# A change to a kernel

A Trainium2 kernel in raw Bass. Each change is traced through the code before it is run; then its result is given, and at the end why.

## The inputs

From the reference program:

~~~python
D_MODEL = 1024
BATCH = 1
SEQ = 256
DEPTH = 1
N_META = 16
POOL_WINDOWS = (2, 4, 8, 16)
N_POOL_GROUPS = 4
POOL_WIDTH = D_MODEL
POOL_GROUP_DIM = POOL_WIDTH // N_POOL_GROUPS
DN_HEADS = 8
DN_HEAD_DIM = 128
DN_WIDTH = DN_HEADS * DN_HEAD_DIM
CONV_WIDTH = 4
CHUNK = 64
N_EXPERT_GROUPS = 4
EXPERTS_PER_GROUP = 8
N_EXPERTS = N_EXPERT_GROUPS * EXPERTS_PER_GROUP
TOP_K_IN_GROUP = 2
D_FF_EXPERT = 512
NORM_EPS = 1e-6
PROJ_SPLITS = [POOL_WIDTH, POOL_WIDTH + 3 * DN_WIDTH, POOL_WIDTH + 4 * DN_WIDTH,
               POOL_WIDTH + 4 * DN_WIDTH + DN_HEADS, POOL_WIDTH + 4 * DN_WIDTH + 2 * DN_HEADS,
               POOL_WIDTH + 4 * DN_WIDTH + 2 * DN_HEADS + D_MODEL]
PROJ_COLS = POOL_WIDTH + 4 * DN_WIDTH + 2 * DN_HEADS + 2 * D_MODEL
kernel_name = "hybrid_pool_gdn_hiermoe_block"
~~~

The reference program's inputs, by name, type and shape:

~~~text
x: float32 [1, 256, 1024]
meta_tokens: float32 [16, 1024]
norm_mix_w: float32 [1, 1024]
w_in: float32 [1, 1024, 7184]
conv_w: float32 [1, 4, 3072]
pool_w: float32 [1, 4, 256, 256]
pool_scale: float32 [1, 1024]
a_log: float32 [1, 8]
dt_bias: float32 [1, 8]
dn_norm_w: float32 [1, 128]
w_out: float32 [1, 1024, 1024]
norm_ffn_w: float32 [1, 1024]
router_group_w: float32 [1, 1024, 4]
router_group_b: float32 [1, 4]
router_expert_w: float32 [1, 1024, 32]
router_expert_b: float32 [1, 32]
expert_w_gate: float32 [1, 4, 8, 1024, 512]
expert_w_up: float32 [1, 4, 8, 1024, 512]
expert_w_down: float32 [1, 4, 8, 512, 1024]
norm_final_w: float32 [1024]
~~~

## The kernel

This version passes the check below. Parts that the changes do not touch are left out, as marked.

~~~python
from contextlib import ExitStack
import numpy as np
import concourse.bass as bass
from concourse import mybir
F32 = mybir.dt.float32
F32R = mybir.dt.float32r
I32 = mybir.dt.int32
U32 = mybir.dt.uint32
ALU = mybir.AluOpType
ACT = mybir.ActivationFunctionType
AX = mybir.AxisListType
P = 128
D = 1024
KT = D // P
META = 16
SEQ = 256
TT = SEQ // P
L = META + SEQ
HEADS = 8
CH = 96
PAD = 16
LP = PAD + L
NC_ = LP // CH
REAL = PAD + META
TAPS = 4
LEVELS = [2, 4, 8, 16, 32, 64]
NL = len(LEVELS)
GROUPS = 4
PER_GROUP = 8
EXPERTS = GROUPS * PER_GROUP
FF = 512
EPS = 1e-6
NEG = -1e30
COL = {"P": 0, "q": 1024, "k": 2048, "v": 3072, "z": 4096, "gA": 5136, "gB": 6160}
COL_AB = 5120
WIN_SLOTS = 3
HI_SLOTS = 2
CHUNK = 4096
SLOTS = 64
SPLIT = 3
PASSES = -(-SEQ // SLOTS)
DESK = 6192
CONSTS = {n: i + 1 for i, n in enumerate(["ident", "ones", "eps", "abz", "masks", "mups", "kqv_zero"])}
RINGS = 3
PAIRS = EXPERTS // 2
QUADS = EXPERTS // 4
PARTS = 4
ROOMS = 2
WIDE = 4 * SLOTS
KQV = 4
ROW_CONV, ROW_MIX, ROW_POOL, ROW_DN, ROWS = 0, 96, 104, 112, 113
def plan_rounds():
    order = []
    tile = 0
    for r in range(HEADS + 3):
        kinds = [(t, r) for t in "kqv"] if r < HEADS else []
        j = r - 3
        if j >= 0:
            kinds = [("z", j), ("gB", j)] + kinds
            if j >= 2:
                kinds += [("P", j), ("P", j + 1)] if j % 2 == 0 else [("gA", j - 1), ("gA", j)]
        kinds += {0: [("P", 0), ("P", 1)], 1: [("gA", 0)], 2: [("gA", 1)]}.get(r, [])
        fill = []
        for t, j2 in kinds:
            fill += [("proj", tile, t, j2, k) for k in range(KT)]
            fill += [("take", tile, t, j2)]
            if r == 0 and t in "kq":
                fill += [("decay" if t == "k" else "dexp", j2)]
            if t == "v":
                fill += [("silu", x, j2) for x in "kqv"]
            tile += 1
        lists = [fill]
        if 0 <= r - 1 < HEADS:
            h = r - 1
            exps = [("dexp", h + 1)] if h + 1 < HEADS else []
            lists.append([("norm", h)] + exps + [("gram", h), ("turn", h)] + [(s, h, lv) for lv in range(SPLIT) for s in ("lx", "ly")])
        if 0 <= r - 2 < HEADS:
            h = r - 2
            lists.append([(s, h, lv) for lv in range(SPLIT, NL) for s in ("lx", "ly")] + [("solve", h)])
        if 0 <= r - 3 < HEADS:
            h = r - 3
            lists.append([("s0", h), ("sa", h, 1), ("sb", h, 1), ("sa", h, 2), ("sb", h, 2), ("onorm", h), ("out", h)])
        at = [((i + 1) / len(lst), n, i) for n, lst in enumerate(lists) for i in range(len(lst))]
        order += [lists[n][i] for _, n, i in sorted(at)]
        if j >= 0 and j % 2 == 1:
            order += [("mix", j)]
        if r + 1 < HEADS:
            order += [("decay", r + 1)]
    return order
ORDER = plan_rounds()
PSUM_OF = {
# ... lines 92 to 109 left out
WHERE, USES = plan_banks()
TILES = [(s[2], s[3]) for s in ORDER if s[0] == "take"]
OT_ORDER = []
# ... lines 113 to 117 left out
OT_AT = {k: n + 1 for n, k in enumerate(OT_ORDER)}
TILE_OF = {t: n for n, t in enumerate(TILES)}
def uses(n, k, slots):
    return (n - k + slots - 1) // slots
def build_block(nc, x, meta_tokens, norm_mix_w, w_in, conv_w, pool_w, pool_scale, a_log, dt_bias, dn_norm_w,
# ... lines 123 to 125 left out
    with ctx:
        def sb(name, shape, dt=F32):
            return ctx.enter_context(nc.sbuf_tensor(name, shape, dt))
        def sem(name):
            return ctx.enter_context(nc.semaphore(name))
        class Named:
            def __init__(self):
                self.made = {}
            def __call__(self, name):
                if name not in self.made:
                    self.made[name] = sem("s_" + name)
                return self.made[name]
        S = Named()
        with nc.sbuf_tensor("ring", [P, 9, CHUNK], F32) as ring:
# ... lines 140 to 144 left out
        def take(n, rows=P):
            at[0] += n
            assert at[0] <= room.shape[1], at[0]
            return room[0:rows, at[0] - n:at[0]]
        def take_rounded(n):
            at[1] += n
            return rounded[:, at[1] - n:at[1]]
# ... lines 152 to 162 left out
        DT = take(KQV * LP, CH).rearrange("p (h c t) -> p h c t", h=KQV, c=NC_)
# ... lines 164 to 166 left out
        def chunks(n, rows=CH):
            return take(n * NC_, rows).rearrange("p (c t) -> p c t", c=NC_)
        def two_chunks():
            return take(2 * LP, CH).rearrange("p (b c t) -> p b c t", b=2, c=NC_)
# ... lines 171 to 178 left out
        def aliased(name, shape, dt=F32):
            with nc.sbuf_tensor(name, shape, dt) as t:
                pass
            return t
        late = aliased("late", [P, TT * D])
        xlo = sb("xlo", [P, TT, D], F32R)
        xn = late[:].rearrange("p (i d) -> p i d", i=TT)
# ... lines 186 to 193 left out
        def lay(shape, rows=P):
            n = int(np.prod(shape))
            desk_at[0] += n
            assert desk_at[0] <= DESK, desk_at[0]
            v = desk[0:rows, desk_at[0] - n:desk_at[0]]
            names = "abcd"[:len(shape)]
            return v if len(shape) == 1 else v.rearrange(f"p ({' '.join(names)}) -> p {' '.join(names)}", **dict(zip(names[1:], shape[1:])))
# ... lines 201 to 215 left out
        ysb = aliased("ysb", [P, D])
        ylo = sb("ylo", [P, D], F32R)
        yhi = sb("yhi", [P, D], F32R)
        hres = aliased("hres", [P, TT, D])
        xhi = sb("xhi", [P, TT, D], F32R)
        wfin = sb("wfin", [P, D])
# ... lines 222 to 224 left out
        eps = sb("eps", [P, 1])
# ... lines 226 to 236 left out
        def plane(i, rows=CH, n=24):
            return small[0:rows, i, 0:n]
        def plane3(i, rows=CH):
            return small[0:rows, i, 0:24].rearrange("p (c h) -> p c h", c=NC_)
        X_, AX_, E_, LN_, RL_, SP_, G_, EB_, BETA_, NBETA_, GAM_, EGAM_, CD_, KD_, GL_, SKB_ = range(16)
        MS_, RS_, OSS_, ORS_ = 16, 17, 18, 20
        banks = ctx.enter_context(nc.psum_tensor("banks", [P, 8, 512], F32))
        pb = [banks[:, i, :] for i in range(8)]
# ... lines 245 to 248 left out
        def lay_bench(shape):
            n = int(np.prod(shape))
            desk_at[0] += n
            assert desk_at[0] <= bench.shape[1], desk_at[0]
            v = bench[:, desk_at[0] - n:desk_at[0]]
            names = "abcd"[:len(shape)]
            return v if len(shape) == 1 else v.rearrange(f"p ({' '.join(names)}) -> p {' '.join(names)}", **dict(zip(names[1:], shape[1:])))
# ... lines 256 to 262 left out
        wslot = lay_bench([2])
# ... lines 264 to 266 left out
        rs = sb("rs", [P, TT, 24])
# ... lines 268 to 271 left out
        before = sb("before", [P, P])
        most = sb("most", [P, 8])
        mosti = sb("mosti", [P, 1], I32)
        w_in_v = w_in[0].rearrange("(k p) n -> p k n", p=P)
        gate_v = expert_w_gate[0].rearrange("g e (p k) f -> (g e) p (k f)", p=P)
        up_v = expert_w_up[0].rearrange("g e (p k) f -> (g e) p (k f)", p=P)
        down_v = expert_w_down[0].rearrange("g e (s p j) d -> (g e) p s (j d)", s=2, p=P)
        def filled(eng, key):
            b, n = WHERE[key]
            eng.wait_ge(full[b], n + 1)
            return pb[b]
        def taken(eng, key):
            b, n = WHERE[key]
            eng.wait_ge(free[b], n + 1)
        def fills(ins, key):
            ins.then_inc(full[WHERE[key][0]], 1)
        def takes(ins, key):
            ins.then_inc(free[WHERE[key][0]], 1)
        def bank(pe, key):
            b, n = WHERE[key]
            if n >= 1:
                pe.wait_ge(free[b], n)
            return pb[b]
        LIST = {"k": 0, "q": 1, "v": 2}
        def overflow(eng, one_pass):
            eng.wait_ge(S("most"), 1)
            count = eng.value_load(mosti[0:1, 0:1], min_val=0, max_val=SEQ)
            with eng.If(count > SLOTS):
                with eng.Fori(1, PASSES) as ps:
                    one_pass(ps)
        block = ctx.enter_context(nc.Block())
        @block.sync
        def _(sp):
            sp.dma_start(prm[ROW_CONV:ROW_CONV + 96, :], conv_w[0].rearrange("j (c p) -> (j c) p", p=P)).then_inc(S("params_land"), 16)
            for row, a in ((ROW_MIX, norm_mix_w), (ROW_POOL, pool_scale), (ROW_DN, dn_norm_w)):
                n = a.shape[1] // P
                sp.dma_start(prm[row:row + n, :], a[0].rearrange("(c p) -> c p", p=P)).then_inc(S("params_land"), 16)
            sp.dma_start(wab[:, :, :], w_in_v[:, :, COL_AB:COL_AB + 16]).then_inc(S("params_land"), 16)
            sp.dma_start(gain[:], norm_ffn_w[0].rearrange("(p k) -> p k", k=KT)).then_inc(S("gain_land"), 16)
            for i, a in ((0, a_log), (1, dt_bias)):
                sp.dma_start(bc8[:, i, :], a[0:1, :].to_broadcast([CH, 8])).then_inc(S("params_land"), 16)
            def load_tile(n):
                t, j = TILES[n]
                if n >= WIN_SLOTS:
                    sp.wait_ge(S("wlo"), n - WIN_SLOTS + 1)
                c = COL[t] + j * P
                sp.dma_start(win[:, n % WIN_SLOTS], w_in_v[:, :, c:c + P]).then_inc(win_land[n % WIN_SLOTS], 16)
                if t == "P" and j % 2 == 0:
                    g = j // 2
                    if g >= 2:
                        filled(sp, ("m1", 2 * g - 3))
                    sp.dma_start(poolw[:, g % 2], pool_w[0, g].rearrange("(a p) c -> p a c", p=P)).then_inc(S(f"poolw_land{g % 2}"), 16)
            for n in range(WIN_SLOTS):
                load_tile(n)
            def load_chunk(e, c):
                dst = ring[:, 3 * (e % RINGS) + c, :]
                if c == 2:
                    dst = dst.rearrange("p (s m) -> p s m", s=2)
                sp.dma_start(dst, (gate_v, up_v, down_v)[c][e]).then_inc(S(f"w_land{3 * (e % RINGS) + c}"), 16)
            for c in range(3):
                load_chunk(0, c)
            sp.dma_start(wfin[:], norm_final_w[None, :].to_broadcast([P, D])).then_inc(S("wf_land"), 16)
            for n in range(WIN_SLOTS, len(TILES)):
                load_tile(n)
            for k in range(KT):
                n = len(TILES) + k
                if k < WIN_SLOTS:
                    sp.wait_ge(S("wlo"), n - WIN_SLOTS + 1)
                else:
                    sp.wait_ge(S("wout_used"), k - WIN_SLOTS + 1)
                sp.dma_start(wout[:, n % WIN_SLOTS, :], w_out[0, k * P:(k + 1) * P, :]).then_inc(win_land[n % WIN_SLOTS], 16)
            filled(sp, ("m1", HEADS - 1))
            sp.dma_start(routw[:, :, 0:GROUPS], router_group_w[0].rearrange("(p k) n -> p k n", p=P)).then_inc(S("rout_land"), 16)
            sp.dma_start(routw[:, :, GROUPS:36], router_expert_w[0].rearrange("(p k) n -> p k n", p=P)).then_inc(S("rout_land"), 16)
            sp.dma_start(rbias[:, 0:GROUPS], router_group_b[0:1, :].to_broadcast([P, GROUPS])).then_inc(S("rout_land"), 16)
            sp.dma_start(rbias[:, GROUPS:36], router_expert_b[0:1, :].to_broadcast([P, EXPERTS])).then_inc(S("rout_land"), 16)
            sp.wait_ge(S("outproj"), 1)
            def one_pass(ps):
                base = EXPERTS * ps
                again = not isinstance(ps, int)
                for e in range(EXPERTS):
                    for c, used in enumerate(("gate", "up", "y")):
                        if e >= RINGS:
                            sp.wait_ge(S(used), base + (e - RINGS + 1))
                        elif again:
                            sp.wait_ge(S(used), base)
                        if again or e:
                            load_chunk(e, c)
            one_pass(0)
            overflow(sp, one_pass)
            for i in range(TT):
                sp.wait_ge(S("final"), i + 1)
                sp.dma_start(out[0, i * P:(i + 1) * P, :], xn[:, i, :]).then_inc(S("stored"), 16)
            sp.wait_ge(S("stored"), TT * 16)
        @block.scalar
        def _(act):
            for i in range(TT):
                act.dma_start(hres[:, i, :], x[0, i * P:(i + 1) * P, :]).then_inc(S(f"x_land{i}"), 16)
            act.dma_start(hn[0:META, 2, :], meta_tokens).then_inc(S("meta_land"), 16)
            def warm(f, n):
                act.wait_ge(S("consts"), CONSTS["eps"])
                nc.scalar.activation(small[:, MS_, 8 + n:9 + n], eps[:], f).then_inc(S("warm"), 1)
            warm(ACT.Sqrt, 0)
            act.wait_ge(S("meta_land"), 16)
            junk = merged[:].rearrange("p k t -> p (k t)")[:, 0:D]
            for i in range(3):
# ... lines 378 to 380 left out
                if i:
                    act.wait_ge(S("ms"), i)
                nc.scalar.activation(junk[0:rows], hn[0:META, 2, :] if i == 2 else hres[:, i, :], ACT.Square,
                                     scale=1.0 / 32.0, accum_out=small[0:rows, MS_, i:i + 1]).then_inc(S("ms"), 1)
            act.wait_ge(S("ms"), 3)
            act.wait_ge(S("consts"), CONSTS["eps"])
            nc.scalar.activation(small[:, MS_, 4:6], small[:, MS_, 0:2], ACT.Sqrt, bias=eps[:]).then_inc(S("rms"), 1)
            nc.scalar.activation(small[0:META, MS_, 6:7], small[0:META, MS_, 2:3], ACT.Sqrt, bias=eps[0:META]).then_inc(S("rms"), 1)
            act.wait_ge(S("params_land"), 7 * 16)
            nc.scalar.activation(wabhi[:], wab[:], ACT.Copy).then_inc(S("wabhi"), 1)
            def round_tile(n):
                act.wait_ge(win_land[n % WIN_SLOTS], 16 * (n // WIN_SLOTS + 1))
                nc.scalar.activation(whi[:, n % HI_SLOTS], win[:, n % WIN_SLOTS].rearrange("p k c -> p (k c)"), ACT.Copy).then_inc(S("whi"), 1)
# ... lines 394 to 440 left out
            def copy(dst, key, n, rows=CH, **kw):
                p = filled(act, key)
                takes(nc.scalar.activation(dst, p[0:rows, 0:NC_ * n].rearrange("p (c t) -> p c t", c=NC_), ACT.Copy, **kw), key)
# ... lines 444 to 533 left out
            for i in range(TT):
                act.wait_ge(S("xn"), i + 1)
                nc.scalar.activation(xhi[:, i, :], xn[:, i, :], ACT.Copy).then_inc(S("xhi"), 1)
            for i in range(TT):
                act.wait_ge(S("rexp_in"), i + 1)
                nc.scalar.activation(rs[:, i, 8:12], rt[:, i, 0, 0:GROUPS], ACT.Exp, bias=rs[:, i, 2:3],
                                     accum_out=rs[:, i, 3:4]).then_inc(S("rexp"), 1)
                nc.scalar.activation(rs[:, i, 4:5], rs[:, i, 5:6], ACT.Exp).then_inc(S("rexp"), 1)
            def one_pass(ps):
                base = EXPERTS * ps
                again = not isinstance(ps, int)
                for e in range(EXPERTS):
                    n = e + base
                    pair, g = e // 2, e % 2
                    first = e == 0 and not again
                    act.wait_ge(S("gate"), n + 1)
                    if not first:
                        act.wait_ge(S("hmid"), n)
                    nc.scalar.activation(sgate[:], pb[1][:, 0:FF // 2], ACT.Silu).then_inc(S("sgate"), 1)
                    act.wait_ge(S("hTp"), n + 1)
                    if not first:
                        act.wait_ge(S("y"), n)
                    nc.scalar.activation(hT[:].rearrange("p a b -> p (a b)"), pb[1][:, FF // 2:FF], ACT.Copy).then_inc(S("hT"), 1)
                    act.wait_ge(S("y"), n + 1)
                    if g == 0 and not first:
                        act.wait_ge(S("given"), pair + PAIRS * ps)
                    for half in range(2):
                        nc.scalar.activation(ysb[g * SLOTS:(g + 1) * SLOTS, half * 512:(half + 1) * 512],
                                             pb[3][half * 64:half * 64 + SLOTS, :], ACT.Copy).then_inc(S("ysb"), 1)
                    if g == 1:
                        act.wait_ge(S("ysb"), 2 * n + 2)
                        act.wait_ge(S("give"), PAIRS * ps + (pair + 1))
                        nc.scalar.activation(yhi[:], ysb[:], ACT.Copy, scale=wslot[:, 0:1]).then_inc(S("yhi"), 1)
            one_pass(0)
            overflow(act, one_pass)
            warm(ACT.Sqrt, 3)
            act.wait_ge(S("experts_done"), 1)
            for i in range(TT):
                if i:
                    act.wait_ge(S("ms"), 3 + TT + i)
                nc.scalar.activation(hres[:, 0, :], banks[:, 4 + 2 * i:6 + 2 * i, :].rearrange("p b c -> p (b c)"), ACT.Square, scale=1.0 / 32.0,
                                     accum_out=rs[:, i, 12:13]).then_inc(S("ms"), 1)
            for i in range(TT):
                act.wait_ge(S("ms"), 3 + TT + i + 1)
                nc.scalar.activation(rs[:, i, 23:24], rs[:, i, 12:13], ACT.Sqrt, bias=eps[:]).then_inc(S("rms"), 1)
        @block.gpsimd
        def _(pool):
            done = [0]
            def chain(ins):
                done[0] += 1
                ins.then_inc(S("pool_chain"), 1)
                pool.wait_ge(S("pool_chain"), done[0])
# ... lines 586 to 589 left out
            nc.gpsimd.memset(ones[:], 1.0).then_inc(S("consts"), 1)
            nc.gpsimd.memset(eps[:], EPS).then_inc(S("consts"), 1)
            nc.gpsimd.memset(abT[:, 0:PAD], 0.0).then_inc(S("consts"), 1)
            chain(nc.gpsimd.memset(uincl[:], 1.0))
# ... lines 594 to 625 left out
            def mask_blocks(h, lv):
                nc.gpsimd.tensor_tensor(OTb[:, h % 2, lv % 2], ATb[:, h % 2], mup[:, 1 + lv:2 + lv, :].to_broadcast([CH, NC_, CH]), ALU.mult).then_inc(S("OT"), 1)
            def lo_tile(n):
                pool.wait_ge(S("whi"), n + 1)
                w = win[:, n % WIN_SLOTS].rearrange("p k c -> p (k c)")
                nc.gpsimd.tensor_tensor(wlo[:, n % HI_SLOTS], w, whi[:, n % HI_SLOTS].bitcast(F32), ALU.subtract).then_inc(S("wlo"), 1)
# ... lines 632 to 687 left out
        @block.vector
        def _(dve):
            V = nc.vector
            counts = {"dve_chain": 0, "dve_chain_over": 0, "dve_chain_last": 0}
            which = ["dve_chain"]
            def chain(ins):
                counts[which[0]] += 1
                ins.then_inc(S(which[0]), 1)
                dve.wait_ge(S(which[0]), counts[which[0]])
            dve.wait_ge(S("rms"), 2)
            chain(V.reciprocal(small[:, RS_, 0:2], small[:, MS_, 4:6]))
            chain(V.reciprocal(small[0:META, RS_, 2:3], small[0:META, MS_, 6:7]))
            for i in range(3):
                rows = META if i == 2 else P
                src = hn[0:META, 2, :] if i == 2 else hres[:, i, :]
                V.tensor_scalar(hn[0:rows, i, :], src, small[0:rows, RS_, i:i + 1], None, ALU.mult).then_inc(S("hn"), 1)
            dve.wait_ge(S("prmp"), 1)
            V.tensor_copy(prmT[:], pb[7][:, 0:ROWS]).then_inc(S("prmT"), 1)
            dve.wait_ge(S("prmT"), 1)
            chain(V.tensor_scalar(halfs[:], prmT[:, ROW_POOL:ROWS], 0.5, None, ALU.mult))
            dve.wait_ge(S("wabhi"), 1)
            V.tensor_tensor(wablo[:], wab[:], wabhi[:].bitcast(F32), ALU.subtract).then_inc(S("wablo"), 1)
            for k in range(KT):
                dve.wait_ge(S("uhi"), k + 1)
                V.scalar_tensor_tensor(ulo[:, k, :], pb[k % 4][:, 0:L], prmT[:, ROW_MIX + k:ROW_MIX + k + 1], uhi[:, k, :].bitcast(F32),
                                       ALU.mult, ALU.subtract).then_inc(S("ulo"), 1)
            dve.wait_ge(S("abt"), 1)
            dve.wait_ge(S("params_land"), 7 * 16)
# ... lines 716 to 734 left out
            def c3(ap, n=CH):
                return ap.rearrange("p (c t) -> p c t", c=NC_)
            def per_token(i, h, n):
                return plane3(i)[:, :, h:h + 1].to_broadcast([CH, NC_, n])
            def spread(mask, n=CH):
                return mask.rearrange("p (o t) -> p o t", o=1).to_broadcast([CH, NC_, n])
# ... lines 741 to 892 left out
            def both(f):
                for i in range(TT):
                    counts["dve_chain"] += 1
                    f(i).then_inc(S("dve_chain"), 1)
                dve.wait_ge(S("dve_chain"), counts["dve_chain"])
# ... lines 898 to 931 left out
            def one_pass(ps):
                again = not isinstance(ps, int)
                experts, pairs, parts = EXPERTS * ps, PAIRS * ps, QUADS * PARTS * ps
                def slots_of(q):
                    if again or q:
                        dve.wait_ge(S("gathered"), parts + q * PARTS)
                    for t in range(TT):
                        for g in range(4):
                            ins = V.tensor_scalar(hot[:, t, g * SLOTS:(g + 1) * SLOTS], iota_c[:], plan[:, 4 * q + g, t:t + 1], None, ALU.is_equal)
                    ins.then_inc(S("hot"), 1)
                def bring(q, part):
                    n = q * PARTS + part
                    dve.wait_ge(S("gathered"), parts + (n + 1))
                    if part == 0 and (again or q >= ROOMS):
                        dve.wait_ge(S("up"), experts + (4 * q - 4))
                    per = KT // PARTS
                    gains = gain[:, per * part:per * (part + 1)].rearrange("p (k o) -> p k o", o=1)
                    V.tensor_tensor(xgT[:, q % ROOMS, per * part:per * (part + 1), :],
                                    pb[part if q == 0 and not again else 0][:].rearrange("p (k s) -> p k s", k=per),
                                    gains.to_broadcast([P, per, WIDE]), ALU.mult).then_inc(S("xgT"), 1)
                def lower(i):
                    dve.wait_ge(S("yhi"), pairs + (i + 1))
                    V.scalar_tensor_tensor(ylo[:], ysb[:], wslot[:, 0:1], yhi[:].bitcast(F32), ALU.mult, ALU.subtract).then_inc(S("ylo"), 1)
                if again:
                    for i in range(TT):
                        V.tensor_scalar(plan[:, :, i], plan[:, :, i], -float(SLOTS), None, ALU.add).then_inc(S("fewer"), 1)
                    dve.wait_ge(S("fewer"), TT * ps)
                slots_of(0)
                for part in range(PARTS):
                    bring(0, part)
                for e in range(EXPERTS):
                    q, j, i, g = e // 4, e % 4, e // 2, e % 2
                    if g == 0 and i:
                        lower(i - 1)
                    if j == 0 and q + 1 < QUADS:
                        slots_of(q + 1)
                    dve.wait_ge(S("sgate"), experts + (e + 1))
                    dve.wait_ge(S("up"), experts + (e + 1))
                    if again or e:
                        dve.wait_ge(S("hTp"), experts + e)
                    V.tensor_tensor(hmid[:], pb[2][:, 0:FF // 2].rearrange("s (p j) -> s j p", j=2),
                                    sgate[:].rearrange("s (p j) -> s j p", j=2), ALU.mult).then_inc(S("hmid"), 1)
                    if g == 0:
                        if again or i:
                            dve.wait_ge(S("givep"), pairs + i)
                        for t in range(TT):
                            for f in range(2):
                                ins = V.tensor_scalar(hotw[:, t, f, :], iota_c[:], plan[:, e + f, t:t + 1], plan[:, e + f, TT + t:TT + t + 1], ALU.is_equal, ALU.mult)
                        ins.then_inc(S("hotw"), 1)
                    if q + 1 < QUADS:
                        bring(q + 1, j)
                    if g == 1:
                        dve.wait_ge(S("givep"), pairs + (i + 1))
                        if again or i:
                            dve.wait_ge(S("given"), pairs + i)
                        V.tensor_reduce(wslot[:, 0:1], pb[2][:, FF // 2:FF // 2 + TT * P], AX.X, ALU.add).then_inc(S("wslot"), 1)
                        V.tensor_scalar(give[:], pb[2][:, FF // 2:FF // 2 + TT * P], 0.0, None, ALU.is_gt).then_inc(S("give"), 1)
                        dve.wait_ge(S("wslot"), pairs + (i + 1))
                lower(PAIRS - 1)
            one_pass(0)
            which[0] = "dve_chain_over"
            overflow(dve, one_pass)
            which[0] = "dve_chain_last"
            for i in range(TT):
                dve.wait_ge(S("rms"), 2 + TT + i + 1)
                chain(V.reciprocal(rs[:, i, 21:22], rs[:, i, 23:24]))
                dve.wait_ge(S("wf_land"), 16)
                V.scalar_tensor_tensor(xn[:, i, :], banks[:, 4 + 2 * i:6 + 2 * i, :].rearrange("p b c -> p (b c)"), rs[:, i, 21:22], wfin[:],
                                       ALU.mult, ALU.mult).then_inc(S("final"), 1)
        @block.tensor
        def _(pe):
            T = nc.tensor
# ... lines 1004 to 1013 left out
            def parts(o, hi, lo, k, lo_at):
                for n, (a, b) in enumerate(((hi, uhi), (hi, ulo), (lo, uhi))):
                    ins = T.matmul(o, a, b[:, k, lo_at:L], start=(k == 0 and n == 0), stop=(k == KT - 1 and n == 2))
                return ins
# ... lines 1018 to 1022 left out
            def project(n, t, k):
                if k == 0:
                    pe.wait_ge(S("wlo"), n + 1)
                    bank(pe, ("proj", n))
                p = pb[WHERE[("proj", n)][0]]
                lo = 0 if t in "kqvP" else META
                ins = parts(p[:, 0:L - lo], whi[:, n % HI_SLOTS, k * P:(k + 1) * P], wlo[:, n % HI_SLOTS, k * P:(k + 1) * P], k, lo)
                if k == KT - 1:
                    fills(ins, ("proj", n))
# ... lines 1032 to 1044 left out
            def per_chunk(key, rows, width, product):
                p = bank(pe, key)
                for c in range(NC_):
                    ins = product(p[0:rows, c * width:(c + 1) * width], c)
                fills(ins, key)
# ... lines 1050 to 1072 left out
                    def part(i, c):
                        return kqv[:, h % KQV, i, c * CH:(c + 1) * CH]
# ... lines 1075 to 1181 left out
            T.matmul(pb[3][:, 192:224], ones[:], rt[:, 0, 8, :], start=True, stop=False)
            T.matmul(pb[3][:, 192:224], ones[:], rt[:, 1, 8, :], start=False, stop=True).then_inc(S("pos"), 1)
            def one_pass(ps):
                again = not isinstance(ps, int)
                experts, pairs, parts = EXPERTS * ps, PAIRS * ps, QUADS * PARTS * ps
                def gather(q, part):
                    n = q * PARTS + part
                    pe.wait_ge(S("hot"), QUADS * ps + (q + 1))
                    if again or q:
                        pe.wait_ge(S("xgT"), parts + n)
                    else:
                        pe.wait_ge(S("xlo"), TT)
                        pe.wait_ge(S("most"), 1)
                    p = pb[0 if again or q else part]
                    per = KT // PARTS
                    for k in range(per):
                        ch = (part * per + k) * P
                        for t in range(TT):
                            for x in (xhi, xlo):
                                ins = T.matmul(p[:, k * WIDE:(k + 1) * WIDE], x[:, t, ch:ch + P], hot[:, t, :],
                                               start=(t == 0 and x is xhi), stop=(t == TT - 1 and x is xlo))
                    ins.then_inc(S("gathered"), 1)
                def landed(e, c):
                    loads = [ps * uses(EXPERTS, k, RINGS) for k in range(RINGS)][e % RINGS]
                    pe.wait_ge(S(f"w_land{3 * (e % RINGS) + c}"), 16 * (loads + (e // RINGS + 1)))
                def gate_up(e):
                    q, j, i, g = e // 4, e % 4, e // 2, e % 2
                    first = e == 0 and not again
                    pe.wait_ge(S("xgT"), parts + PARTS * (q + 1))
                    for c, name in ((0, "gate"), (1, "up")):
                        landed(e, c)
                        if not first:
                            pe.wait_ge(S("hmid"), experts + e)
                            if c == 0:
                                pe.wait_ge(S("hT"), experts + e)
                            elif g == 0:
                                pe.wait_ge(S("give"), pairs + i)
                        w = ring[:, 3 * (e % RINGS) + c, :].rearrange("p (k f) -> p k f", k=KT)
                        for kt in range(KT):
                            for half in range(2):
                                ins = T.matmul(pb[1 + c][half * 64:half * 64 + SLOTS, 0:256], xgT[:, q % ROOMS, kt, j * SLOTS:(j + 1) * SLOTS],
                                               w[:, kt, half * 256:(half + 1) * 256], start=(kt == 0), stop=(kt == KT - 1), skip_group_check=True)
                        ins.then_inc(S(name), 1)
                def spread(i):
                    pe.wait_ge(S("ylo"), pairs + (i + 1))
                    pe.wait_ge(S("give"), pairs + (i + 1))
                    for t in range(TT):
                        for half in range(2):
                            for y in (yhi, ylo):
                                ins = T.matmul(pb[4 + 2 * t + half], give[:, t * P:(t + 1) * P], y[:, half * 512:(half + 1) * 512],
                                               start=False, stop=True, skip_group_check=True)
                    ins.then_inc(S("given"), 1)
                def down(e):
                    i, g = e // 2, e % 2
                    pe.wait_ge(S("hmid"), experts + (e + 1))
                    for b in range(2):
                        ins = T.transpose(pb[1][:, FF // 2 + b * P:FF // 2 + (b + 1) * P], hmid[:, b, :], ident[:])
                    ins.then_inc(S("hTp"), 1)
                    if g == 1:
                        pe.wait_ge(S("hotw"), pairs + (i + 1))
                        for t in range(TT):
                            ins = T.transpose(pb[2][:, FF // 2 + t * P:FF // 2 + (t + 1) * P], hotw[:, t].rearrange("p g s -> p (g s)"), ident[:])
                        ins.then_inc(S("givep"), 1)
                    pe.wait_ge(S("hT"), experts + (e + 1))
                    landed(e, 2)
                    if again or e:
                        pe.wait_ge(S("ysb"), 2 * experts + 2 * e)
                    w = ring[:, 3 * (e % RINGS) + 2, :].rearrange("p (s j d) -> p s j d", s=2, j=2)
                    for f in range(4):
                        side, b = f // 2, f % 2
                        for half in range(2):
                            ins = T.matmul(pb[3][half * 64:half * 64 + SLOTS, :], hT[:, b, side * 64:side * 64 + SLOTS],
                                           w[:, side, b, half * 512:(half + 1) * 512], start=(f == 0), stop=(f == 3), skip_group_check=True)
                    ins.then_inc(S("y"), 1)
# ... lines 1256 to 1262 left out
                    if q + 1 < QUADS:
                        gather(q + 1, j)
                    down(e)
                spread(PAIRS - 1)
                pe.wait_ge(S("given"), pairs + PAIRS)
            one_pass(0)
            overflow(pe, one_pass)
            pe.sem_inc(S("experts_done"), 1)
_INS = ["x", "meta_tokens", "norm_mix_w", "w_in", "conv_w", "pool_w", "pool_scale", "a_log", "dt_bias", "dn_norm_w",
        "w_out", "norm_ffn_w", "router_group_w", "router_group_b", "router_expert_w", "router_expert_b",
        "expert_w_gate", "expert_w_up", "expert_w_down", "norm_final_w"]
_OUTS = [((1, SEQ, D), "float32")]
def kernel(**inputs):
# ... lines 1276 to 1281 left out
    for name in _INS:
        a = _np.ascontiguousarray(inputs[name])
        arrays[f"in_{name}_dram"] = a
        args.append(nc.dram_tensor(f"in_{name}_dram", a.shape, _mybir.dt.from_np(a.dtype), kind="ExternalInput").ap())
    for i, (shape, dtype) in enumerate(_OUTS):
        dt = _mybir.dt.from_np(_np.dtype(dtype))
        args.append(nc.dram_tensor(f"out_{i}_dram", shape, dt, kind="ExternalOutput").ap())
# ... lines 1289 to 1293 left out
~~~

## The check

Each version is built for the chip and then run in the instruction-level simulator with its race detector on. The run must end, and the outputs must be finite and agree with the reference within bounds. A version can fail by a data race, a semaphore race, a deadlock, NaN or inf, wrong values, a read of memory that it has not written, or a refusal by the build. The simulator fills memory that was never written with NaN and refuses most reads of bytes that still belong to an earlier tile.

## Change 1, to the kernel above

~~~diff
--- before.py
+++ after.py
@@ -47,6 +47,8 @@
 PARTS = 4
 ROOMS = 2
 WIDE = 4 * SLOTS
+LOOK = EXPERTS - 8
+YS = 2 * EXPERTS - 1
 KQV = 4
 ROW_CONV, ROW_MIX, ROW_POOL, ROW_DN, ROWS = 0, 96, 104, 112, 113
 def plan_rounds():
@@ -293,12 +295,16 @@
                 pe.wait_ge(free[b], n)
             return pb[b]
         LIST = {"k": 0, "q": 1, "v": 2}
-        def overflow(eng, one_pass):
+        def fullest(eng):
             eng.wait_ge(S("most"), 1)
-            count = eng.value_load(mosti[0:1, 0:1], min_val=0, max_val=SEQ)
-            with eng.If(count > SLOTS):
+            return eng.value_load(mosti[0:1, 0:1], min_val=0, max_val=SEQ)
+        def overflow(eng, count, one_pass, rest):
+            with eng.If(count <= SLOTS):
+                rest(False)
+            with eng.Else():
                 with eng.Fori(1, PASSES) as ps:
                     one_pass(ps)
+                rest(True)
         block = ctx.enter_context(nc.Block())
         @block.sync
         def _(sp):
@@ -327,7 +333,10 @@
                 dst = ring[:, 3 * (e % RINGS) + c, :]
                 if c == 2:
                     dst = dst.rearrange("p (s m) -> p s m", s=2)
-                sp.dma_start(dst, (gate_v, up_v, down_v)[c][e]).then_inc(S(f"w_land{3 * (e % RINGS) + c}"), 16)
+                    for s in range(2):
+                        sp.dma_start(dst[:, s, :], down_v[e][:, s, :]).then_inc(S(f"down_land{2 * (e % RINGS) + s}"), 16)
+                else:
+                    sp.dma_start(dst, (gate_v, up_v)[c][e]).then_inc(S(f"w_land{3 * (e % RINGS) + c}"), 16)
             for c in range(3):
                 load_chunk(0, c)
             sp.dma_start(wfin[:], norm_final_w[None, :].to_broadcast([P, D])).then_inc(S("wf_land"), 16)
@@ -358,10 +367,12 @@
                         if again or e:
                             load_chunk(e, c)
             one_pass(0)
-            overflow(sp, one_pass)
-            for i in range(TT):
-                sp.wait_ge(S("final"), i + 1)
-                sp.dma_start(out[0, i * P:(i + 1) * P, :], xn[:, i, :]).then_inc(S("stored"), 16)
+            count = fullest(sp)
+            with sp.If(count > SLOTS):
+                with sp.Fori(1, PASSES) as ps:
+                    one_pass(ps)
+            sp.wait_ge(S("final"), 1)
+            sp.dma_start(out[0, 0:P, :], xn[:, 0, :]).then_inc(S("stored"), 16)
             sp.wait_ge(S("stored"), TT * 16)
         @block.scalar
         def _(act):
@@ -554,28 +565,49 @@
                     if not first:
                         act.wait_ge(S("y"), n)
                     nc.scalar.activation(hT[:].rearrange("p a b -> p (a b)"), pb[1][:, FF // 2:FF], ACT.Copy).then_inc(S("hT"), 1)
+                    last = e == EXPERTS - 1
+                    if last and not again:
+                        warm(ACT.Sqrt, 3)
                     act.wait_ge(S("y"), n + 1)
                     if g == 0 and not first:
-                        act.wait_ge(S("given"), pair + PAIRS * ps)
-                    for half in range(2):
+                        act.wait_ge(S("given"), 2 * (pair + PAIRS * ps))
+                    for half in range(1 if last else 2):
                         nc.scalar.activation(ysb[g * SLOTS:(g + 1) * SLOTS, half * 512:(half + 1) * 512],
                                              pb[3][half * 64:half * 64 + SLOTS, :], ACT.Copy).then_inc(S("ysb"), 1)
                     if g == 1:
-                        act.wait_ge(S("ysb"), 2 * n + 2)
+                        act.wait_ge(S("ysb"), YS * ps + 2 * e + (1 if last else 2))
                         act.wait_ge(S("give"), PAIRS * ps + (pair + 1))
-                        nc.scalar.activation(yhi[:], ysb[:], ACT.Copy, scale=wslot[:, 0:1]).then_inc(S("yhi"), 1)
+                        for half in range(2):
+                            if last and half == 1:
+                                act.wait_ge(S("ysb_side"), 1 * ps + 1)
+                            nc.scalar.activation(yhi[:, half * 512:(half + 1) * 512], ysb[:, half * 512:(half + 1) * 512],
+                                                 ACT.Copy, scale=wslot[:, 0:1]).then_inc(S("yhi"), 1)
+                    if e == LOOK and not again:
+                        counted.append(fullest(act))
+            def finish(over):
+                junk3 = ysb[:, 0:512]
+                for half in range(2):
+                    if over:
+                        act.wait_ge(S("experts_done"), 1)
+                    else:
+                        act.wait_ge(S("given"), 2 * PAIRS - 1 + half)
+                    for i in range(TT):
+                        n = 2 * half + i
+                        if n:
+                            act.wait_ge(S("ms_last"), n)
+                        nc.scalar.activation(junk3, pb[4 + 2 * i + half][:], ACT.Square, scale=1.0 / 32.0,
+                                             accum_out=rs[:, i, 12 + half:13 + half]).then_inc(S("ms_last"), 1)
+                act.wait_ge(S("ms_sum"), 1)
+                nc.scalar.activation(rs[:, :, 15:16], rs[:, :, 14:15], ACT.Sqrt, bias=eps[:]).then_inc(S("rms_last"), 1)
+                act.wait_ge(S("inv_last"), 1)
+                act.wait_ge(S("gained"), 4)
+                nc.scalar.activation(xn[:, 1, 0:512], xn[:, 1, 0:512], ACT.Copy, scale=rs[:, 1, 21:22]).then_inc(S("final_side"), 1)
+                act.wait_ge(S("final_side"), 1)
+                act.wait_ge(S("final"), 2)
+                act.dma_start(out[0, P:2 * P, :], xn[:, 1, :]).then_inc(S("stored"), 16)
+            counted = []
             one_pass(0)
-            overflow(act, one_pass)
-            warm(ACT.Sqrt, 3)
-            act.wait_ge(S("experts_done"), 1)
-            for i in range(TT):
-                if i:
-                    act.wait_ge(S("ms"), 3 + TT + i)
-                nc.scalar.activation(hres[:, 0, :], banks[:, 4 + 2 * i:6 + 2 * i, :].rearrange("p b c -> p (b c)"), ACT.Square, scale=1.0 / 32.0,
-                                     accum_out=rs[:, i, 12:13]).then_inc(S("ms"), 1)
-            for i in range(TT):
-                act.wait_ge(S("ms"), 3 + TT + i + 1)
-                nc.scalar.activation(rs[:, i, 23:24], rs[:, i, 12:13], ACT.Sqrt, bias=eps[:]).then_inc(S("rms"), 1)
+            overflow(act, counted[0], one_pass, finish)
         @block.gpsimd
         def _(pool):
             done = [0]
@@ -688,7 +720,7 @@
         @block.vector
         def _(dve):
             V = nc.vector
-            counts = {"dve_chain": 0, "dve_chain_over": 0, "dve_chain_last": 0}
+            counts = {"dve_chain": 0, "dve_chain_over": 0}
             which = ["dve_chain"]
             def chain(ins):
                 counts[which[0]] += 1
@@ -950,8 +982,11 @@
                                     pb[part if q == 0 and not again else 0][:].rearrange("p (k s) -> p k s", k=per),
                                     gains.to_broadcast([P, per, WIDE]), ALU.mult).then_inc(S("xgT"), 1)
                 def lower(i):
-                    dve.wait_ge(S("yhi"), pairs + (i + 1))
-                    V.scalar_tensor_tensor(ylo[:], ysb[:], wslot[:, 0:1], yhi[:].bitcast(F32), ALU.mult, ALU.subtract).then_inc(S("ylo"), 1)
+                    for half in range(2):
+                        cols = slice(half * 512, (half + 1) * 512)
+                        dve.wait_ge(S("yhi"), 2 * pairs + (2 * i + half + 1))
+                        V.scalar_tensor_tensor(ylo[:, cols], ysb[:, cols], wslot[:, 0:1], yhi[:, cols].bitcast(F32),
+                                               ALU.mult, ALU.subtract).then_inc(S("ylo"), 1)
                 if again:
                     for i in range(TT):
                         V.tensor_scalar(plan[:, :, i], plan[:, :, i], -float(SLOTS), None, ALU.add).then_inc(S("fewer"), 1)
@@ -983,21 +1018,40 @@
                     if g == 1:
                         dve.wait_ge(S("givep"), pairs + (i + 1))
                         if again or i:
-                            dve.wait_ge(S("given"), pairs + i)
+                            dve.wait_ge(S("given"), 2 * pairs + 2 * i)
                         V.tensor_reduce(wslot[:, 0:1], pb[2][:, FF // 2:FF // 2 + TT * P], AX.X, ALU.add).then_inc(S("wslot"), 1)
                         V.tensor_scalar(give[:], pb[2][:, FF // 2:FF // 2 + TT * P], 0.0, None, ALU.is_gt).then_inc(S("give"), 1)
                         dve.wait_ge(S("wslot"), pairs + (i + 1))
+                    if e == LOOK and not again:
+                        counted.append(fullest(dve))
+                dve.wait_ge(S("y"), experts + EXPERTS)
+                V.tensor_copy(ysb[SLOTS:2 * SLOTS, 512:1024], pb[3][SLOTS:2 * SLOTS, :]).then_inc(S("ysb_side"), 1)
+                dve.wait_ge(S("ysb_side"), 1 * ps + 1)
                 lower(PAIRS - 1)
+            def finish(over):
+                which[0] = "dve_chain_last" + ("_over" if over else "")
+                counts[which[0]] = 0
+                dve.wait_ge(S("wf_land"), 16)
+                for half in range(2):
+                    cols = slice(half * 512, (half + 1) * 512)
+                    if over:
+                        dve.wait_ge(S("experts_done"), 1)
+                    else:
+                        dve.wait_ge(S("given"), 2 * PAIRS - 1 + half)
+                    for i in range(TT):
+                        V.tensor_tensor(xn[:, i, cols], pb[4 + 2 * i + half][:], wfin[:, cols], ALU.mult).then_inc(S("gained"), 1)
+                dve.wait_ge(S("ms_last"), 4)
+                V.tensor_tensor(rs[:, :, 14:15], rs[:, :, 12:13], rs[:, :, 13:14], ALU.add).then_inc(S("ms_sum"), 1)
+                dve.wait_ge(S("rms_last"), 1)
+                V.reciprocal(rs[:, :, 21:22], rs[:, :, 15:16]).then_inc(S("inv_last"), 1)
+                dve.wait_ge(S("inv_last"), 1)
+                dve.wait_ge(S("gained"), 4)
+                V.tensor_scalar(xn[:, 0, :], xn[:, 0, :], rs[:, 0, 21:22], None, ALU.mult).then_inc(S("final"), 1)
+                V.tensor_scalar(xn[:, 1, 512:1024], xn[:, 1, 512:1024], rs[:, 1, 21:22], None, ALU.mult).then_inc(S("final"), 1)
+            counted = []
             one_pass(0)
             which[0] = "dve_chain_over"
-            overflow(dve, one_pass)
-            which[0] = "dve_chain_last"
-            for i in range(TT):
-                dve.wait_ge(S("rms"), 2 + TT + i + 1)
-                chain(V.reciprocal(rs[:, i, 21:22], rs[:, i, 23:24]))
-                dve.wait_ge(S("wf_land"), 16)
-                V.scalar_tensor_tensor(xn[:, i, :], banks[:, 4 + 2 * i:6 + 2 * i, :].rearrange("p b c -> p (b c)"), rs[:, i, 21:22], wfin[:],
-                                       ALU.mult, ALU.mult).then_inc(S("final"), 1)
+            overflow(dve, counted[0], one_pass, finish)
         @block.tensor
         def _(pe):
             T = nc.tensor
@@ -1201,9 +1255,9 @@
                                 ins = T.matmul(p[:, k * WIDE:(k + 1) * WIDE], x[:, t, ch:ch + P], hot[:, t, :],
                                                start=(t == 0 and x is xhi), stop=(t == TT - 1 and x is xlo))
                     ins.then_inc(S("gathered"), 1)
-                def landed(e, c):
+                def landed(e, c, name=None):
                     loads = [ps * uses(EXPERTS, k, RINGS) for k in range(RINGS)][e % RINGS]
-                    pe.wait_ge(S(f"w_land{3 * (e % RINGS) + c}"), 16 * (loads + (e // RINGS + 1)))
+                    pe.wait_ge(S(name or f"w_land{3 * (e % RINGS) + c}"), 16 * (loads + (e // RINGS + 1)))
                 def gate_up(e):
                     q, j, i, g = e // 4, e % 4, e // 2, e % 2
                     first = e == 0 and not again
@@ -1223,14 +1277,14 @@
                                                w[:, kt, half * 256:(half + 1) * 256], start=(kt == 0), stop=(kt == KT - 1), skip_group_check=True)
                         ins.then_inc(S(name), 1)
                 def spread(i):
-                    pe.wait_ge(S("ylo"), pairs + (i + 1))
                     pe.wait_ge(S("give"), pairs + (i + 1))
-                    for t in range(TT):
-                        for half in range(2):
+                    for half in range(2):
+                        pe.wait_ge(S("ylo"), 2 * pairs + (2 * i + half + 1))
+                        for t in range(TT):
                             for y in (yhi, ylo):
                                 ins = T.matmul(pb[4 + 2 * t + half], give[:, t * P:(t + 1) * P], y[:, half * 512:(half + 1) * 512],
                                                start=False, stop=True, skip_group_check=True)
-                    ins.then_inc(S("given"), 1)
+                        ins.then_inc(S("given"), 1)
                 def down(e):
                     i, g = e // 2, e % 2
                     pe.wait_ge(S("hmid"), experts + (e + 1))
@@ -1243,12 +1297,15 @@
                             ins = T.transpose(pb[2][:, FF // 2 + t * P:FF // 2 + (t + 1) * P], hotw[:, t].rearrange("p g s -> p (g s)"), ident[:])
                         ins.then_inc(S("givep"), 1)
                     pe.wait_ge(S("hT"), experts + (e + 1))
-                    landed(e, 2)
                     if again or e:
-                        pe.wait_ge(S("ysb"), 2 * experts + 2 * e)
+                        pe.wait_ge(S("ysb"), YS * ps + 2 * e)
+                    if again and e == 0:
+                        pe.wait_ge(S("ysb_side"), 1 * ps)
                     w = ring[:, 3 * (e % RINGS) + 2, :].rearrange("p (s j d) -> p s j d", s=2, j=2)
                     for f in range(4):
                         side, b = f // 2, f % 2
+                        if b == 0:
+                            landed(e, side, f"down_land{2 * (e % RINGS) + side}")
                         for half in range(2):
                             ins = T.matmul(pb[3][half * 64:half * 64 + SLOTS, :], hT[:, b, side * 64:side * 64 + SLOTS],
                                            w[:, side, b, half * 512:(half + 1) * 512], start=(f == 0), stop=(f == 3), skip_group_check=True)
@@ -1263,11 +1320,17 @@
                     if q + 1 < QUADS:
                         gather(q + 1, j)
                     down(e)
+                    if e == LOOK and not again:
+                        counted.append(fullest(pe))
                 spread(PAIRS - 1)
-                pe.wait_ge(S("given"), pairs + PAIRS)
+                if again:
+                    pe.wait_ge(S("given"), 2 * pairs + 2 * PAIRS)
+            def finish(over):
+                if over:
+                    pe.sem_inc(S("experts_done"), 1)
+            counted = []
             one_pass(0)
-            overflow(pe, one_pass)
-            pe.sem_inc(S("experts_done"), 1)
+            overflow(pe, counted[0], one_pass, finish)
 _INS = ["x", "meta_tokens", "norm_mix_w", "w_in", "conv_w", "pool_w", "pool_scale", "a_log", "dt_bias", "dn_norm_w",
         "w_out", "norm_ffn_w", "router_group_w", "router_group_b", "router_expert_w", "router_expert_b",
         "expert_w_gate", "expert_w_up", "expert_w_down", "norm_final_w"]
~~~

### Trace

1. The diff, hunk by hunk.
- Constants: `LOOK` = 24, `YS` = 63.
- `overflow` becomes `fullest` plus an If/Else with `rest`.
- `load_chunk`: c == 2 becomes two DMAs on `down_land0..5`.
- SP tail: its own If, then a store of `xn[:, 0, :]` only.
- ACT `one_pass`: warm moved, `given` doubled, last `ysb` half dropped, `yhi` by halves, `ysb_side` wait.
- ACT `finish`: squares of banks 4 to 7 into `ysb[:, 0:512]`, sqrt, half of `xn[:, 1]`, a store.
- DVE: `dve_chain_last` dropped, `lower` by halves, `given` doubled, side copy of `pb[3]`, new `finish`.
- PE: `landed` takes a name, `spread` by halves, `down` waits by side, the `given` wait only if `again`, `experts_done` only in the over branch.

2. Down weights. The ring slot seen as `[P, 2, 2048]` receives `down_v[e][:, s, :]`, which is `[P, 2048]`. Semaphore `2 * (e % RINGS) + s` runs 0..5, one per slot and side. PE waits at f=0 (side 0) and f=2 (side 1) for `16 * (loads + e // RINGS + 1)`. For e=0 that is 16, for e=4 on ring 1 it is 32, for e=31 on ring 1 it is 176: the 11th load (1, 4, ..., 31). Reloading waits on `y`, which the last matmul of `down` raises. Each in-flight buffer has its own semaphore, as the Trainium skill asks of DMAs. The counts agree.

3. `ysb` counts. A pass makes 31*2 + 1 = 63 increments, equal to `YS`. Expert 1: ACT waits 4 and four have been made. Expert 31: `2*31 + 1` = 63. PE before `down(e)` waits 2e, so 62 at e=31. In pass 1, e=0 waits 63 and also `ysb_side >= 1`, so both readers of `pb[3]` from the previous pass are finished. Could the DVE read of `pb[3]` be overwritten in pass 0? No later `down` exists there.

4. Side copy. DVE copies `pb[3][64:128]` to `ysb[64:128, 512:1024]`; that is g=1, half=1 of the removed ACT copy, with the same partitions on both sides. Is the destination free? DVE waited `given >= 2*i` = 30 at e=31, which is spread(14) with both halves read. ACT writes `ysb[64:128, 0:512]` meanwhile: disjoint columns. Both engines read bank 3 together, ACT in partitions 0 to 63 and DVE in 64 to 127. The Trainium skill's PSUM page says different quadrants of a bank may be accessed at once.

5. Halves of `yhi` and `ylo`. Per pass there are 32 increments of each. `lower(15)` waits `yhi` 31 then 32. `spread(15)` waits `ylo` 31 then 32, and raises `given` to 31 then 32. If `ysb` and `ylo` share bytes (each `aliased` tensor is released before the next `sb`), `lower` half 0 writes columns 0:512 while ACT may read 512:1024 for `yhi` half 1. These are disjoint. ACT reads half 1 only after `ysb_side >= 1`. DVE reads half 0 only after `yhi` 31, which follows ACT's `ysb >= 63`. `yhi` is rewritten for pair i after `given >= 2i`, reached at g == 0 and inherited at g == 1.

6. Cycle at the last expert. PE `down(31)` needs `hmid`, `hotw`, `hT`, `ysb` 62. DVE gives `hotw` and `give` before it waits `y` 32. ACT gives `hT`, runs warm, then waits `y` 32, `give` 16, `ysb_side`. DVE's side copy depends on `y` only. No cycle appears. The doubled `given` waits: i=1 waits 2, i=8 waits 16, i=15 waits 30; in pass 1, e=1 waits 32.

7. Branching. `counted` is assigned before ACT, DVE and PE each call `one_pass(0)`, and e=24 fills it when `again` is false. Exactly one of `finish(False)` and `finish(True)` runs. In the over branch PE waits `given` at the end of each trip, then raises `experts_done`, so both readers see all banks complete. In the other branch ACT and DVE wait 31 and 32; matmuls complete in program order, so 31 covers banks 4 and 6, and 32 covers 5 and 7. PE writes 5 and 7 while 4 and 6 are read: other banks.

8. Arithmetic in `finish`. Squares with scale 1/32 give a quarter-free sum of x²/1024 per half, into `rs` columns 12 and 13; their sum in 14 is the mean; `Sqrt` with `eps` goes to 15; the reciprocal to 21. "Quarter-free" is loose wording; each half simply contributes its part of the mean. `ms_last` reaches 4 before the sum. `xn` is bank times `wfin`, then times column 21: the same product as before. ACT scales `xn[:, 1, 0:512]`, DVE `xn[:, 1, 512:1024]` and `xn[:, 0, :]`, all after `gained >= 4` and `inv_last`.

9. Junk and `xn` bytes. `junk3` covers `ysb[:, 0:512]`, possibly `ylo`'s first half. Its last reader is `spread(15)` half 0, closed by `given >= 31`; successive squares wait `ms_last >= n`. `xn` may share `xlo`; its last reader is `gather(7, 3)` at e=27, before `given` 31 on the same in-order PE.

10. Do ACT and DVE collide in PSUM in `finish`? Both wait `given >= 31`, then ACT reads `pb[4]` for `Square` and DVE reads `pb[4]` for the multiply; next `pb[6]`, `pb[5]`, `pb[7]` in the same order. No semaphore orders the two before `ms_last >= 4`, which comes after DVE's reads. They touch the same bank and all quadrants. The Trainium skill's PSUM page states that the chip raises `PSUM_COLLISION` even for two reads. As memory contents, two reads do not conflict. Whether the simulator's detector counts a read against a read cannot be settled from the printed lines. This stays open.

11. Stores. SP stores `xn[:, 0]` after `final >= 1`; ACT stores `xn[:, 1]` after `final >= 2` and `final_side >= 1`. `stored` gets 16 from each, and its only wait is the full 32, so no partial count can satisfy it. `final` comes from DVE alone, in order.

12. Removed waits. The `rms` and `ms` tail is replaced by `rms_last`, `ms_last`, `ms_sum`. `wf_land` is kept before the first use of `wfin`. PE's dropped `given` wait is covered by the `given` waits in both `finish` bodies. Lines 1256 to 1262 are left out and may hold other waits.

13. Weighing. Counts, bytes, branches and arithmetic close. The riskiest new access is the paired ACT and DVE read of banks 4 to 7. No line orders the pair, but `given` orders both after the only writer, so no write races with a read. A detector that takes read/read bank overlap as a conflict would report B first. Otherwise the run ends with the right values. The forecast is a pass, with that reservation.

Verdict before the run: it passes the check (chance of passing: 66 in 100).

### Result

The version failed with a data race.

~~~text
PsumBankConflict: PSUM bank conflict (core 0): Activation READ(banks) and the earlier DVE READ(banks) both use PSUM bank 4, partitions 0-31, and nothing orders them: the earlier instruction is DVE instruction #742 and engine Activation is only synchronized with DVE instructions through #740.
Prior Instruction I-4707 : DVE TensorTensor wait:S[s_given]>=31 out=[dt.float32@late_set:[[2048, 128], [1, 512]]] in=[dt.float32@banks_set+2048:[[4096, 128], [1, 512]], dt.float32@wfin_set:[[1024, 128], [1, 512]]] op=AluOpType.mult  update:S[s_gained]++1
Current Instruction I-2037 : ACT Activation wait:S[s_given]>=31 out=[dt.float32@ysb_set:[[1024, 128], [1, 512]], dt.float32@rs_set+12:[[48, 128], [1, 1]]] in=[dt.float32@banks_set+2048:[[4096, 128], [1, 512]], 0, 0.03125, 0] func=ActivationFunctionType.Square  update:S[s_ms_last]++1
~~~

## Trying a fix

Step 10 found this fault and left it open. Activation I-2037, the `Square` with `update:S[s_ms_last]++1`, and DVE I-4707, the `mult` with `update:S[s_gained]++1`, both read bank 4 behind `s_given >= 31`. Each square must wait for DVE's product on that bank.

~~~diff
--- before.py
+++ after.py
@@ -596,4 +596,5 @@
                         if n:
                             act.wait_ge(S("ms_last"), n)
+                        act.wait_ge(S("gained"), n + 1)
                         nc.scalar.activation(junk3, pb[4 + 2 * i + half][:], ACT.Square, scale=1.0 / 32.0,
                                              accum_out=rs[:, i, 12 + half:13 + half]).then_inc(S("ms_last"), 1)
~~~

DVE raises `gained` once each for banks 4, 6, 5, 7, the order in which ACT squares them, so `gained >= n + 1` closes all four pairs in both branches; DVE never returns to a bank. DVE's products wait for nothing from the squares, so no cycle arises. Bank 3 is read in separate quadrants. The remaining risk is a second fault, likely in the overlaps of `ysb` and `ylo` or in left-out lines. Chance of passing: 85 in 100.

The patched version passed the check.

The run confirms that `gained >= n + 1` orders the reads of banks 4 to 7; the branch that a run did not take stays unproven, and the patched version was not run on a chip. It cures the fault. "Each square must wait for DVE's product" is too strong: DVE's products could wait on `ms_last` instead. ACT and DVE lose their shared start, but ACT may still square one bank while DVE reads the next.

## Why change 1 failed

The deciding rule is the one on the Trainium skill's PSUM page: two different engines on one bank and quadrant at once collide, reads included. A chip whose reads overlap would raise `PSUM_COLLISION` and mostly return wrong data to the readers. That was not run.

Before the change, the removed chain through `ms` and `rms` protected these lines. ACT had squared a tile's two banks before DVE read them.

The trace in hindsight. Step 10 cited the skill's rule and noted that nothing ordered the pair, then left it open with "As memory contents, two reads do not conflict". It let the absence of a write weigh against the rule it had just cited. The skill gives ScalarE-read with VectorE-read on one bank and quadrant as a measured collision, so the unordered pair was a fault, and the forecast should have been a failure. Step 13 repeated the error: that no write races is true and beside the point.

Step 12 compared the removed waits by name only. The old tail had DVE wait for `S("rms"), 2 + TT + i + 1`, and the ACT `Sqrt` behind it waited for `S("ms"), 3 + TT + i + 1`. Asking what order that chain gave would have shown the loss: `rms_last` now comes after DVE's bank reads, and the patched version puts an order back through `gained`.

Step 4 applied the quadrant rule correctly to bank 3. Step 8's "the same product as before" holds for the factors but not for the rounding: the bank is now multiplied by `wfin` first and by column 21 second, where the old line took them in the other order. The recounted 63, 176, 31 and 32 hold.

To carry over. When a change moves accesses to PSUM on two different engines or removes a wait between them, list the banks and quadrants each engine reads or writes. Require an order between any two accesses to the same bank and quadrant that could otherwise overlap in time, even where both only read. Between two reads, either order will do.
